# A change to a kernel

A Trainium2 kernel in Tile. Each change is traced through the code before it is run; then its result is given, and at the end why.

## The inputs

From the reference program:

~~~python
D_MODEL = 2048
BATCH = 1
SEQ = 512
DEPTH = 2
HEAD_DIM = 128
H_FOX = 6
H_DSA = 6
H_MEM = 4
D_FOX = H_FOX * HEAD_DIM
D_DSA = H_DSA * HEAD_DIM
D_MEMG = H_MEM * HEAD_DIM
D_MIX = D_FOX + D_DSA + D_MEMG
IDX_HEADS = 16
IDX_DIM = 64
INDEX_TOPK = 256
N_MEM = 256
Q_BLOCK = 128
ROPE_THETA = 10000.0
LN_EPS = 1e-5
ALPHA = (2 * DEPTH) ** 0.25
BETA = (8 * DEPTH) ** -0.25
NEG = -1e30
SPLITS = (
    D_FOX, D_FOX, D_FOX, D_FOX, H_FOX,
    D_DSA, D_DSA, D_DSA, D_DSA,
    IDX_HEADS * IDX_DIM, IDX_DIM, IDX_HEADS,
    D_MEMG, D_MEMG,
)
N_IN = sum(SPLITS)
kernel_name = "hybrid_fox_dsa_memory_deepnorm"
_drawn_inputs = setup_inputs
def setup_inputs(seed: int = 0) -> dict:
    key = jax.random.key(seed)
    ks = jax.random.split(key, 8)
    x = jax.random.normal(ks[0], (BATCH, SEQ, D_MODEL), jnp.float32)
    mem = jax.random.normal(ks[1], (BATCH, N_MEM, D_MODEL), jnp.float32)
    w_in = jax.random.normal(ks[2], (DEPTH, D_MODEL, N_IN), jnp.float32) * D_MODEL ** -0.5
    b_forget = 3.0 + 0.5 * jax.random.normal(ks[3], (DEPTH, H_FOX), jnp.float32)
    w_mem_kv = jax.random.normal(ks[4], (DEPTH, D_MODEL, 2 * D_MEMG), jnp.float32) * D_MODEL ** -0.5
    w_out = jax.random.normal(ks[5], (DEPTH, D_MIX, D_MODEL), jnp.float32) * (D_MIX ** -0.5) * BETA
    ln_gain = 1.0 + 0.05 * jax.random.normal(ks[6], (DEPTH, D_MODEL), jnp.float32)
    ln_bias = 0.02 * jax.random.normal(ks[7], (DEPTH, D_MODEL), jnp.float32)
    return {"x": x, "mem": mem, "w_in": w_in, "b_forget": b_forget, "w_mem_kv": w_mem_kv,
            "w_out": w_out, "ln_gain": ln_gain, "ln_bias": ln_bias}
def setup_inputs(seed=0):
    import zlib
    import numpy as np
    out = dict(_drawn_inputs(seed))
    spreads = {}
    factors = {'mem': 3.724, 'b_forget': 22.944, 'w_mem_kv': 3.653}
    for name, (base, spread) in spreads.items():
        noise = np.random.default_rng([zlib.crc32(name.encode()), seed]).standard_normal(out[name].shape)
        drawn = base * np.exp(spread * noise) if base else spread * noise
        out[name] = __import__('jax').numpy.asarray(drawn.astype(out[name].dtype))
    for name, factor in factors.items():
        out[name] = (out[name] * factor).astype(out[name].dtype)
    return out
~~~

## The kernel

This version passes the check below. Parts that the changes do not touch are left out, as marked.

~~~python
import math
from contextlib import ExitStack
import numpy as np
import concourse.bass as bass
import concourse.tile as tile
from concourse import mybir
from concourse._compat import with_exitstack
from concourse.masks import make_identity
F32 = mybir.dt.float32
F32R = mybir.dt.float32r
AF = mybir.ActivationFunctionType
ALU = mybir.AluOpType
AX = mybir.AxisListType
P = 128
DM = 2048
SEQ = 512
NMEM = 256
DEPTH = 2
KT = DM // P
HD = 128
H_FOX, H_DSA, H_MEM = 6, 6, 4
NH = H_FOX + H_DSA + H_MEM
IDX_HEADS, IDX_DIM = 16, 64
TOPK = 128
THETA = 10000.0
LN_EPS = 1e-5
ALPHA = (2 * DEPTH) ** 0.25
NEG = -1e30
TAKEN = -3e38
SCALE = HD ** -0.5
FQ, FK, FV, FG, FL = 0, 768, 1536, 2304, 3072
DQ, DK, DV, DG = 3078, 3846, 4614, 5382
IQ, IK, IW, MQ, MG = 6150, 7174, 7238, 7254, 7766
PACK = {0: (0, 0, 128), 1: (1, 0, 256), 2: (0, 128, 384), 3: (2, 0, 512)}
BANK_W = (512, 256, 512)
PT_PACK = {0: (0, 0), 1: (1, 0), 3: (1, 384), 2: (2, 0)}
PT_W = (512, 512, 256)
HEADS = (("f", 0), ("f", 4), ("f", 5), ("f", 1), ("d", 0), ("d", 1), ("f", 2), ("d", 2), ("d", 3),
         ("f", 3), ("d", 4), ("d", 5))
EARLY = 4
HEAD_CHUNKS = ([(c, h) for h in range(EARLY, H_FOX) for c in ("fq", "fk")]
               + [(c, h) for h in range(H_DSA) for c in ("dq", "dk")])
def head_number(key):
    return key[1] + {"f": 0, "d": H_FOX, "m": H_FOX + H_DSA}[key[0]]
OUT_GROUPS = ((12, 13, 14, 15), *(tuple(head_number(k) for k in HEADS[i:i + 4]) for i in (0, 4, 8)))
ORDER = [n for g in OUT_GROUPS for n in g]
PRODUCTS = {
    "P1": ("a", "A11", (0, 0), ((0, 0, 1), (0, 1, -1))),
    "P7": ("a", "S3", "T3", ((1, 1, -1),)),
    "Q4": ("a", "A22", "T4", ((1, 0, 1),)),
    "P2": ("b", "A12", (1, 0), ((0, 0, 1),)),
    "Q6": ("c", "S2", "T2", ((1, 0, -1),)),
    "Q5": ("c", "S1", "T1", ((1, 1, 1),)),
    "Q3": ("c", "S4", (1, 1), ((0, 1, 1),)),
}
OUT_ORDER = (("P1", 0), ("P1", 1), ("P7", 0), ("P7", 1), ("Q6", 0), ("Q6", 1), ("Q4", 0), ("Q4", 1),
             ("Q5", 0), ("Q5", 1), ("P2", 0), ("Q3", 0), ("P2", 1), ("Q3", 1))
PAIRS = 4
VALUES, GATES = 2, 5
VAL_FIRST = (("P1", 0), ("P1", 1), ("P7", 0), ("P7", 1), ("P2", 0), ("Q6", 0), ("Q6", 1), ("P2", 1),
             ("Q4", 0), ("Q4", 1))
VAL_SECOND = (("Q5", 0), ("Q5", 1), ("Q3", 0), ("Q3", 1))
VAL_CHAIN = {"P1": "d", "P7": "a", "Q6": "a", "Q4": "a", "P2": "b", "Q5": "c", "Q3": "c"}
VAL_OPENS = ("P1", "P7", "P2", "Q5")
VAL_ENDS = ("P1", "Q4", "P2", "Q3")
GROWN = {"Q6": ("P7", (0, 0)), "Q4": ("Q6", (1, 0))}
def layer_chunks(l):
    out = [("small", l, 0, None)]
    for j in range(8):
        out.append(("iq", l, j, IQ + j * P))
    for j in range(H_MEM):
        out += [("mq", l, j, MQ + j * HD), ("mg", l, j, MG + j * HD)]
    out += [("val", l, j, g) for j in range(2 * PAIRS) for g in range(4)]
    for h in range(EARLY, H_FOX):
        out += [("fq", l, h, FQ + h * HD), ("fk", l, h, FK + h * HD)]
    for h in range(H_DSA):
        out += [("dq", l, h, DQ + h * HD), ("dk", l, h, DK + h * HD)]
    for dc in range(4):
        for g in range(4):
            out.append(("out", l, dc, g))
    return out
def all_chunks():
    out = []
    for l in range(DEPTH):
        out += [("mv", l, 0, g) for g in range(4)]
        out += [("mk", l, j, j * HD) for j in range(H_MEM)]
        out += layer_chunks(l)
    return out
def stream():
    wall = all_chunks()
    where = {c: i for i, c in enumerate(wall)}
    out = []
    def product(kind, l, name, pair, gs=(0, 1)):
        right = PRODUCTS[name][2]
        for g in gs:
            if kind == "val" and name in GROWN:
                of, step = GROWN[name]
                src = ("grown", (of, where[kind, l, 2 * pair + step[1], 2 * step[0] + g]))
            elif isinstance(right, str):
                src = ("sum", (kind, l, right, pair, g))
            else:
                src = ("wall", where[kind, l, 2 * pair + right[1], 2 * right[0] + g])
            out.append(({"val": "vs"}.get(kind, kind), l, (name, pair), g, src))
    for i, c in enumerate(wall):
        kind, l, j = c[:3]
        if kind == "out":
            if c == ("out", l, 0, 0):
                for name, pair in OUT_ORDER:
                    product("out", l, name, pair)
        elif kind == "val":
            if c == ("val", l, 0, 0):
                for order in (VAL_FIRST, VAL_SECOND):
                    for pair in range(PAIRS):
                        for name, g in order:
                            product("val", l, name, pair, (g,))
        else:
            out.append((*c, ("wall", i)))
    return out
def value_columns(j):
    c = [np.arange(b, b + EARLY * HD) for b in (FQ, FK)]
    for starts in ({"f": FV, "d": DV}, {"f": FG, "d": DG}):
        c += [np.arange(HD) + starts[k] + h * HD for k, h in HEADS]
    c = np.concatenate(c)
    return c[j * 512:(j + 1) * 512]
def small_columns():
    c = np.zeros(P, np.int64)
    c[0:64] = np.arange(IK, IK + 64)
    c[64:96] = np.tile(np.arange(IW, IW + 16), 2)
    c[96:128] = np.resize(np.arange(FL, FL + H_FOX), 32)
    return c
@with_exitstack
def kernel_body(
    ctx: ExitStack,
    tc: tile.TileContext,
    wall: bass.AP,
    xt_in: bass.AP,
    x_in: bass.AP,
    memt_in: bass.AP,
    bf_in: bass.AP,
    gain: bass.AP,
    bias: bass.AP,
    gcol_in: bass.AP,
    tabs_in: bass.AP,
    out: bass.AP,
):
    nc = tc.nc
    consts = ctx.enter_context(tc.tile_pool(name="consts", bufs=1))
    raws = ctx.enter_context(tc.tile_pool(name="raws", bufs=3))
    whl = ctx.enter_context(tc.tile_pool(name="whl", bufs=4))
    slots = ctx.enter_context(tc.tile_pool(name="slots", bufs=71))
    tiny = ctx.enter_context(tc.tile_pool(name="tiny", bufs=3))
    psum = ctx.enter_context(tc.tile_pool(name="psum", bufs=8, space=bass.MemoryType.PSUM))
    dram = ctx.enter_context(tc.tile_pool(name="dram", bufs=1, space=bass.MemoryType.DRAM))
    ctx.enter_context(tc.manual_schedule())
    count = [0]
    def uid(name):
        count[0] += 1
        return f"{name}_{count[0]}"
    def slot(name, dt=F32, w=512):
        return slots.tile([P, w], dt, tag="s", name=uid(name))
    def bank(name):
        return psum.tile([P, 512], F32, tag="b", name=uid(name))
    def small(name, w, bufs=3):
        return tiny.tile([P, w], F32, tag=name, name=uid(name), bufs=bufs)
    def split(src, hi, lo):
        nc.scalar.activation(hi, src, AF.Copy)
        nc.vector.tensor_tensor(lo, src, hi.bitcast(F32), op=ALU.subtract)
    def product(ps, a, b, start, stop, more=False):
        (ah, al), (bh, bl) = a, b
        nc.tensor.matmul(ps, ah, bh, start=start, stop=False, skip_group_check=more)
        nc.tensor.matmul(ps, ah, bl, start=False, stop=False, skip_group_check=more)
        nc.tensor.matmul(ps, al, bh, start=False, stop=stop, skip_group_check=more)
    chunks = stream()
    raw, parts = {}, {}
    sums = {}
    grows = {}
    place = {c[:4]: i for i, c in enumerate(chunks)}
    for i, (kind, l, j, g, (how, key)) in enumerate(chunks):
        if how == "grown":
            grows[place[kind, l, (key[0], j[1]), g]] = i
    def load_w(i, pieces=1):
        if i < len(chunks) and chunks[i][4][0] != "grown":
            raw[i] = raws.tile([P, DM], F32, tag="raw", name=uid("raw"))
            w = DM // pieces
            kind, key = chunks[i][4]
            src = wall[key] if kind == "wall" else sums[key]
            for c in range(pieces):
                nc.sync.dma_start(raw[i][:, c * w:(c + 1) * w], src[:, c * w:(c + 1) * w])
                if i < 3 and c * 2 % pieces == 0:
                    load_mem(2 * i + c * 2 // pieces)
    def grow_w(i):
        if i in grows:
            n = grows[i]
            nc.gpsimd.dma_start(raw[n], wall[chunks[n][4][1][1]], accum_op=ALU.add,
                                max_dma_last_dim=4 * DM)
    def last_half(i):
        return i >= len(chunks) - 4
    def split_w(n, pieces=1, between=None):
        i, h = divmod(n, 2)
        if i < len(chunks):
            if last_half(i) and n < 2 * len(chunks) - 3:
                parts[n] = []
                for c in range(2):
                    hi, lo = slot("wh", F32R), slot("wl", F32R)
                    split(raw[i][:, h * 1024 + c * 512:h * 1024 + (c + 1) * 512], hi, lo)
                    parts[n].append((hi, lo))
                return
            hi = whl.tile([P, DM // 2], F32R, tag="whi", name=uid("whi"))
            lo = whl.tile([P, DM // 2], F32R, tag="wlo", name=uid("wlo"))
            w = DM // 2 // pieces
            for c in range(pieces):
                r = slice(c * w, (c + 1) * w)
                split(raw[i][:, h * 1024 + c * w:h * 1024 + (c + 1) * w], hi[:, r], lo[:, r])
                if between and c == 0:
                    between()
            parts[n] = (hi, lo)
            if last_half(i):
                parts[n] = [(hi[:, c:c + 512], lo[:, c:c + 512]) for c in (0, 512)]
            if h:
                t = raw.pop(i)
                if i in grows:
                    raw[grows[i]] = t
    mem_raw = {}
    def load_mem(j):
        mem_raw[j] = slot("memraw")
        nc.sync.dma_start(mem_raw[j], memt_in[:, j * 512:(j + 1) * 512])
    memT = {}
    def split_mem(j):
        hi, lo = slot("memh", F32R), slot("meml", F32R)
        split(mem_raw.pop(j), hi, lo)
        memT[j] = (hi, lo)
    xT = {}
    x_raw = {}
    def load_xt(k):
        x_raw[k] = slot("xraw")
        nc.sync.dma_start(x_raw[k], xt_in[:, k * 512:(k + 1) * 512])
    def split_x(k):
        hi, lo = slot("xh", F32R), slot("xl", F32R)
        split(x_raw.pop(k), hi, lo)
        xT[k] = (hi, lo)
    load_w(0, 4)
    load_w(1, 2)
    load_w(2, 2)
    load_mem(6)
    load_mem(7)
    ident = consts.tile([P, P], F32, name="ident")
    make_identity(nc, ident)
    warm = psum.tile([P, 512], F32, tag="b", name="warm")
    for n in range(18):
        nc.tensor.transpose(warm[:, (n % 4) * P:(n % 4 + 1) * P], ident, ident)
    mhalf = consts.tile([P, 1], F32, name="mhalf")
    nc.gpsimd.memset(mhalf, -0.5)
    tabs = consts.tile([P, 2, SEQ], F32, name="tabs")
    cos_d, sin_d = (tabs[:, i, :] for i in range(2))
    gcol = consts.tile([P, 2, KT], F32, name="gcol")
    bfc = consts.tile([P, DEPTH], F32, name="bfc")
    def load_tables():
        nc.sync.dma_start(bfc[96:96 + H_FOX, :], bf_in)
        nc.sync.dma_start(gcol.rearrange("p a b -> p (a b)"), gcol_in)
        nc.sync.dma_start(tabs.rearrange("p a b -> p (a b)"), tabs_in[:, :2 * SEQ])
    index_tabs = []
    def load_index_tables():
        for c in (2, 3):
            index_tabs.append(slot("tab"))
            nc.sync.dma_start(index_tabs[-1], tabs_in[:, c * SEQ:(c + 1) * SEQ])
# ... lines 266 to 269 left out
    def pool_waits():
        mark, seen = small("mark", 1), small("seen", 1)
        nc.vector.tensor_copy(mark, mhalf)
        nc.gpsimd.tensor_tensor(seen, mark, mhalf, op=ALU.mult)
    SUM_STEPS = {"T1": ((0, 0), (0, 1)), "T3": ((0, 1), (1, 1)), "T2": ("T1", (1, 1)),
                 "T4": ("T2", (1, 0))}
    def block(kind, l, pair, g, step):
        return wall[where[kind, l, 2 * pair + step[1], 2 * step[0] + g]]
    def add_weights(key, src):
        nc.gpsimd.dma_start(sums[key], src, accum_op=ALU.add, max_dma_last_dim=4 * DM)
    def weight_sums(kind, l, names, pairs):
        for name in names:
            for n, step in enumerate(SUM_STEPS[name]):
                for pair in pairs:
                    for g in range(2):
                        key = (kind, l, name, pair, g)
                        if isinstance(step, str):
                            src = sums[kind, l, step, pair, g]
                        else:
                            src = block(kind, l, pair, g, step)
                        if now[1] != "values":
# ... lines 291 to 293 left out
                        else:
                            sums[key] = dram.tile([P, DM], F32, name=uid("sum"))
                            nc.gpsimd.dma_start(sums[key], src)
                        yield
    def paced(gen, steps=2):
        n = 0
        for _ in gen:
            n += 1
            while now[1] == "kv":
                yield 1
            yield {"mem": 1, "heads": 1, "out": 3, "index": 1 + now[0]}.get(now[1], steps)
    def all_sums():
        for l in range(DEPTH):
            yield from paced(weight_sums("val", l, ("T3", "T1"), range(PAIRS)))
            while now != (l, "heads"):
                yield 1
            yield from paced(weight_sums("out", l, ("T3", "T1", "T2", "T4"), range(2)))
    crow_d = [dram.tile([H_FOX, SEQ], F32, name=f"crow{l}") for l in range(DEPTH)]
    v_d = {j: dram.tile([SEQ, 512], F32, name=f"v{j}") for j in range(2 * PAIRS)}
    x1_d = dram.tile([SEQ, DM], F32, name="x1")
    active = []
    now = (0, "index")
    before = []
    def begin(gen, wait=0, last=False, whole=False, but=None):
        active.append([wait, gen, last, whole, but])
    def tick(kind=None, half=False):
        for a in sorted(active, key=lambda a: a[2]):
            if half and a[3] or kind and a[4] == kind:
                continue
            if a[0] > 0:
                a[0] -= 1
                continue
            try:
                a[0] = (next(a[1]) or 1) - 1
            except StopIteration:
                active.remove(a)
    def run_all():
        while active:
            tick()
# ... lines 333 to 335 left out
    def gate(key, ps):
        t = slot("tanh")
        nc.scalar.activation(t, ps, AF.Tanh, scale=0.5)
        nc.vector.scalar_tensor_tensor(t, t, 1.0, ps, op0=ALU.add, op1=ALU.mult)
        gates[key] = t
    def heads_out(n, key, po):
        at = ORDER.index(n)
        kh, i, e = at // 8, at % 8 // 2, at % 2
        g = gates.pop(key)
        for t in range(2):
            if e == 0:
                ys[kh, t, i] = slot("y")
            c = slice(t * 256, (t + 1) * 256)
            nc.vector.scalar_tensor_tensor(ys[kh, t, i][:, e * 256:(e + 1) * 256], po[:, c], 0.5,
                                           g[:, c], op0=ALU.mult, op1=ALU.mult)
# ... lines 351 to 391 left out
    def rope(ps, cos, sin, pairs, rows, name):
        t1, t2 = slot(name), slot(name)
        nc.vector.tensor_tensor(t1[:rows], ps[:rows], cos[:rows], op=ALU.mult)
        for a, b, n in pairs:
            nc.vector.tensor_tensor(t2[a:a + n], ps[b:b + n], sin[b:b + n], op=ALU.mult)
        nc.vector.tensor_tensor(t1[:rows], t1[:rows], t2[:rows], op=ALU.add)
        return t1
    def index_rope(ps, rows, first, eng):
        t1, t2 = slot("rope"), slot("rope")
        cos_i, sin_i = index_tabs
        c = slice(first, SEQ)
        for a, b, n in QUARTERS[:rows // 32]:
            nc.scalar.activation(t2[a:a + n, c], ps[b:b + n, c], AF.Copy)
        nc.vector.tensor_tensor(t1[:rows, c], ps[:rows, c], cos_i[:rows, c], op=ALU.mult)
        nc.vector.tensor_tensor(t2[:rows, c], t2[:rows, c], sin_i[:rows, c], op=ALU.mult)
        eng.tensor_tensor(t1[:rows, c], t1[:rows, c], t2[:rows, c], op=ALU.subtract)
        return t1
    HALVES = ((0, 64, 64), (64, 0, 64))
    QUARTERS = ((0, 32, 32), (32, 0, 32), (64, 96, 32), (96, 64, 32))
    idx = {}
    forget = {}
    def small_work(l, sm):
# ... lines 414 to 427 left out
        yield 1
        nc.vector.tensor_scalar(d, e, 2.0, None, op0=ALU.add)
        nc.vector.reciprocal(d, d)
        nc.vector.tensor_tensor(s, e, d, op=ALU.mult)
        nc.vector.tensor_tensor(s2, s, s, op=ALU.mult)
        nc.vector.tensor_scalar(q, s2, 1.0 / 17, None, op0=ALU.mult)
        for n in (15, 13, 11, 9, 7, 5, 3):
            nc.vector.scalar_tensor_tensor(q, q, 1.0 / n, s2, op0=ALU.add, op1=ALU.mult)
            if n == 11:
                yield 1
        nc.vector.scalar_tensor_tensor(q, q, 1.0, s, op0=ALU.add, op1=ALU.mult)
        nc.vector.tensor_scalar(x, x, 0.0, None, op0=ALU.min)
        nc.vector.scalar_tensor_tensor(q, q, -2.0, x, op0=ALU.mult, op1=ALU.add)
        yield 2
        tp = bank("lft")
        for qb in range(4):
            nc.tensor.transpose(tp[:H_FOX, qb * P:(qb + 1) * P],
                                q[:, qb * H_FOX:(qb + 1) * H_FOX], ident)
        r = slice(0, H_FOX)
        ones, crow = slot("ones"), slot("crow")
        nc.gpsimd.memset(ones[r], 1.0)
        nc.vector.tensor_tensor_scan(crow[r], ones[r], tp[r], 0.0, op0=ALU.mult, op1=ALU.add)
        nc.gpsimd.dma_start(crow_d[l], crow[r])
        yield 3
        tp = bank("cqt")
        for qb in range(4):
            nc.tensor.transpose(tp[:, qb * H_FOX:(qb + 1) * H_FOX],
                                crow[r, qb * P:(qb + 1) * P], ident[r, r])
        cq = small("cq", w, bufs=2)
        nc.scalar.activation(cq, tp[:, :w], AF.Copy, scale=1 / SCALE)
        forget["cq"] = cq
    cks, biases = {}, {}
    def load_ck(l, h):
        cks[h] = slot("ck")
        nc.sync.dma_start(cks[h], bass.AP(tensor=crow_d[l].tensor, offset=crow_d[l].offset + h * SEQ,
                                          ap=[[0, P], [1, SEQ]]))
    def forget_bias(l, h):
        ck = cks.pop(h)
        bt = biases[h] = [slot("bt", w=w) for w in BANK_W]
        for qb in range(4):
            b, off, w = PACK[qb]
            c = qb * H_FOX + h
            nc.gpsimd.tensor_scalar(bt[b][:, off:off + w], ck[:, :w], -1 / SCALE,
                                    forget["cq"][:, c:c + 1], op0=ALU.mult, op1=ALU.add)
            d = bt[b][:, off + w - P:off + w]
            nc.gpsimd.affine_select(out=d, in_=d, compare_op=ALU.is_ge, fill=NEG, base=0,
                                    pattern=[[-1, P]], channel_multiplier=1)
        yield 1
    def index_scores(l):
# ... lines 477 to 479 left out
        for h in range(IDX_HEADS):
            st = idx.pop(("q", h))
            ps = [bank("ix") for _ in range(3)]
            for qb in (1, 2, 3):
# ... lines 484 to 487 left out
            for qb in (1, 2, 3):
# ... lines 489 to 493 left out
                if h == 0:
                    nc.vector.tensor_scalar(a, rel, wq, None, op0=ALU.mult)
                else:
                    nc.vector.scalar_tensor_tensor(a, rel, wq, a, op0=ALU.mult, op1=ALU.add)
            yield 1
        a0 = acc[0][:, 0:P]
        nc.gpsimd.memset(a0, 0.0)
        nc.gpsimd.affine_select(out=a0, in_=a0, compare_op=ALU.is_ge, fill=NEG, base=0,
                                pattern=[[-1, P]], channel_multiplier=1)
        for qb in (1, 2, 3):
            b, off, w = PACK[qb]
            d = acc[b][:, off + w - P:off + w]
            nc.gpsimd.affine_select(out=d, in_=d, compare_op=ALU.is_ge, fill=NEG, base=0,
                                    pattern=[[-1, P]], channel_multiplier=1)
        masks[l] = acc
    def top_keys(l):
        acc = masks[l]
        for qb in (1, 2, 3):
# ... lines 512 to 520 left out
            nc.vector.tensor_scalar(a, a, TAKEN / 2, NEG, op0=ALU.is_gt, op1=ALU.mult)
        chosen.add(l)
    def attend(l, kind, h):
        key = (kind, h)
        if kind == "f":
            bt = pr = biases.pop(h)
        q, k = qs.pop(key), ks.pop(key)
        ps = [bank("s") for _ in range(3)]
        for qb in (3, 1, 0, 2):
# ... lines 530 to 532 left out
        if kind == "d":
            assert l in chosen
            bt = masks[l]
            pr = [slot("pr", w=w) for w in BANK_W]
        nm, sums, rec = small("nm", 4), small("sums", 4), small("rec", 4)
        for qb in (3, 1, 0, 2):
            b, off, w = PACK[qb]
            c = slice(off, off + w)
            nc.vector.tensor_tensor_reduce(pr[b][:, c], ps[b][:, c], bt[b][:, c], -SCALE, -TAKEN,
                                           ALU.add, ALU.min, nm[:, qb:qb + 1])
        for qb in (3, 1, 0, 2):
            b, off, w = PACK[qb]
            nc.scalar.activation(pr[b][:, off:off + w], pr[b][:, off:off + w], AF.Exp,
                                 bias=nm[:, qb:qb + 1], scale=-1.0, accum_out=sums[:, qb:qb + 1])
        def probabilities():
            nc.vector.reciprocal(rec, sums)
            for qb in (3, 1, 0, 2):
                b, off, w = PACK[qb]
                nc.scalar.activation(pr[b][:, off:off + w], pr[b][:, off:off + w], AF.Copy,
                                     scale=rec[:, qb:qb + 1])
        before.append(probabilities)
        n = HEADS.index(key)
        load_head(("g", key), GATES + n // 4, n % 4)
        load_head(("v", key), VALUES + n // 4, n % 4)
        yield 2
        tp = [bank("pt") for _ in range(3)]
        for kt in range(4):
            tb, toff = PT_PACK[kt]
            for qb in range(kt, 4):
                b, off, w = PACK[qb]
                nc.tensor.transpose(tp[tb][:, toff + (qb - kt) * P:toff + (qb - kt + 1) * P],
                                    pr[b][:, off + kt * P:off + (kt + 1) * P], ident)
        pt = []
        for b in range(3):
            w = PT_W[b]
            if w == 512:
                hi, lo = slot("pth", F32R), slot("ptl", F32R)
            else:
                both = slot("pthl", F32R)
                hi, lo = both[:, :w], both[:, w:]
            split(tp[b][:, :w], hi, lo)
            pt.append((hi, lo))
        yield 1
        gate(key, turned(("g", key), "gt"))
        v = slot("vh", F32R), slot("vl", F32R)
        split(vraw.pop(("v", key)), *v)
        yield 1
        po = bank("po")
# ... lines 581 to 586 left out
    def operand(name, i, y):
        left[name, i] = slot("yh", F32R), slot("yl", F32R)
        split(y, *left[name, i])
    def early_operands():
        for i in range(4):
            operand("A11", i, ys[0, 0, i])
            if i % 2:
                yield 1
        yield 1
        for i in range(4):
            operand("S3", i, ys[0, 1, i])
            yield 2
    def first_difference(i):
        a, b = ys[0, 0, i], ys[0, 1, i]
        nc.vector.tensor_tensor(b, a, b, op=ALU.subtract)
    def late_operands():
        for i in range(4):
            t = ys.pop((0, 1, i))
            nc.vector.tensor_tensor(t, t, ys[1, 1, i], op=ALU.add)
            ys["S2", i] = t
            yield 1
            operand("S2", i, t)
            yield 1
        for i in range(4):
            operand("A22", i, ys.pop((1, 1, i)))
            yield 1
        for i in range(4):
            t = ys.pop((0, 0, i))
            nc.vector.tensor_tensor(t, t, ys["S2", i], op=ALU.subtract)
            operand("S1", i, t)
            yield 1
        for i in range(4):
            operand("A12", i, ys[1, 0, i])
            t = ys.pop((1, 0, i))
            nc.vector.tensor_tensor(t, t, ys.pop(("S2", i)), op=ALU.subtract)
            yield 1
            operand("S4", i, t)
            yield 1
    vx, vleft, vraw = {}, {}, {}
    def x_block(t, kh, i, e, part):
        return xT[8 * kh + 2 * i + e][part].bitcast(F32)[:, t * 256:(t + 1) * 256]
    def val_sum(name, i, terms, into=None):
        sums = {t: vx.get((t, i), into) for t, _, _ in terms if isinstance(t, str)}
        dst = vx[name, i] = into or slot("vx")
        for e in range(2):
            d = dst[:, e * 256:(e + 1) * 256]
            halves = [sums[t][:, e * 256:(e + 1) * 256] if isinstance(t, str)
                      else x_block(*t, i, e, h) for t, h, _ in terms]
            acc, signs = halves[0], [op for _, _, op in terms]
            for x, op in zip(halves[1:], signs[1:]):
                nc.vector.tensor_tensor(d, acc, x, op=op)
                acc = d
    def val_hi(name, i):
        hi, lo = vleft[name, i] = slot("vxh", F32R), slot("vxl", F32R)
        nc.scalar.activation(hi, vx[name, i], AF.Copy)
    def val_lo(name, i):
        hi, lo = vleft[name, i]
        nc.vector.tensor_tensor(lo, vx.pop((name, i)), hi.bitcast(F32), op=ALU.subtract)
    def val_operands():
        add, sub = ALU.add, ALU.subtract
        a11, a12, a21, a22 = (0, 0), (0, 1), (1, 0), (1, 1)
        for i in range(4):
            val_sum("S3", i, ((a11, 0, add), (a21, 0, sub), (a11, 1, add), (a21, 1, sub)))
            yield 1
        for i in range(4):
            val_hi("S3", i)
            val_sum("S2", i, (("S3", 0, add), (a22, 0, add), (a22, 1, add)))
            yield 1
            val_lo("S3", i)
            yield 1
        for i in range(4):
            hi, lo = vleft["S2", i] = slot("vxh", F32R), slot("vxl", F32R)
            nc.scalar.activation(hi, vx["S2", i], AF.Copy, scale=-1.0)
            yield 1
            nc.vector.scalar_tensor_tensor(lo, vx["S2", i], -1.0, hi.bitcast(F32),
                                           op0=ALU.mult, op1=ALU.subtract)
        yield from wait_for("P7")
        making.append("S1")
        for n in range(9):
            if n < 4:
                val_sum("S1", n, ((a11, 0, add), ("S2", 0, sub), (a11, 1, add)))
            elif n < 8:
                val_sum("S4", n - 4, ((a12, 0, add), ("S2", 0, sub), (a12, 1, add)),
                        vx.pop(("S2", n - 4)))
            yield 1
            if n == 4:
                yield from wait_for("Q6")
            if n:
                name, i = (("S1", n - 1), ("S4", n - 5))[n > 4]
                val_lo(name, i)
            if n < 8:
                val_hi(*(("S1", n), ("S4", n - 4))[n > 3])
# ... lines 679 to 681 left out
    def wait_for(name):
        while name not in val_done:
            yield 1
    def val_left(name, i, e, st):
        if name in ("A11", "A12", "A22"):
            t, kh = int(name[1]) - 1, int(name[2]) - 1
            c = t * 256 + st * P
            return tuple(a[:, c:c + P] for a in xT[8 * kh + 2 * i + e])
        c = e * 256 + st * P
        return tuple(a[:, c:c + P] for a in vleft[name, i])
    def val_out(name, pair, ps):
        if pair == PAIRS - 1:
            val_done.append(name)
            for k in [k for k in vleft if k[0] == PRODUCTS[name][1]]:
                del vleft[k]
        j = 2 * pair
        for st in range(2):
            m1, m7 = ("M1", pair, st), ("M7", pair, st)
            if name in ("P1", "P7"):
                d = vraw[m1 if name == "P1" else m7] = slot("vraw")
                nc.scalar.activation(d, ps[st], AF.Copy)
            elif name == "P2":
                d = slot("vraw")
                nc.vector.tensor_tensor(d, ps[st], vraw[m1], op=ALU.add)
                begin(store_v(d, (j, st)), 1)
            elif name == "Q6":
                d, e = slot("vraw"), vraw.pop(m7)
                nc.vector.scalar_tensor_tensor(d, ps[st], -1.0, vraw[m1], op0=ALU.mult,
                                               op1=ALU.subtract)
                nc.vector.tensor_tensor(e, e, d, op=ALU.add)
                begin(store_v(d, (j + 1, 2 + st)), 1)
                begin(store_v(e, (j + 1, st)), 1)
            elif name == "Q4":
                d = vraw.pop(m1)
                nc.vector.tensor_tensor(d, d, ps[st], op=ALU.add)
                begin(store_v(d, (j, 2 + st)), 1)
            else:
                d = slot("vraw")
                nc.scalar.activation(d, ps[st], AF.Copy)
                begin(store_v(d, (j + 1, st + 2 * (name == "Q5")), True), 1)
    stored = {}
    def store_v(t, key, add=False):
        stored[key] = stored.get(key, 0) + 1
        j, st = key
        to = v_d[j][st * P:(st + 1) * P, :]
        if add:
            nc.gpsimd.dma_start(to, t, accum_op=ALU.add)
        else:
            nc.gpsimd.dma_start(to, t)
        yield 1
    def load_head(key, j, c):
        assert all(stored[j, st] == 1 + j % 2 for st in range(4))
        t = vraw[key] = slot("vraw")
        nc.sync.dma_start(t.rearrange("p (s c) -> p s c", s=4),
                          v_d[j].rearrange("(s p) c -> p s c", s=4)[:, :, c * HD:(c + 1) * HD])
    def turned(key, name):
        t = vraw.pop(key)
        tp = bank(name)
        for st in range(4):
            nc.tensor.transpose(tp[:, st * P:(st + 1) * P], t[:, st * P:(st + 1) * P], ident)
        return tp
    def load_qk(h):
        for j in range(2):
            load_head(("qk"[j], h), j, h)
    def qk_head(h):
        for name, to in (("q", qs), ("k", ks)):
            tp = turned((name, h), "qk")
            hi, lo = slot("qh", F32R), slot("ql", F32R)
            split(tp, hi, lo)
            to["f", h] = (hi, lo)
            yield 1
    z, stats = {}, {}
    def load_res(l, st, dc):
        z[st, dc] = slot("z")
        src = x_in if l == 0 else x1_d
        nc.gpsimd.dma_start(z[st, dc], src[st * P:(st + 1) * P, dc * 512:(dc + 1) * 512])
    def norm_stats(st):
        mv, rs = small("mv", 2, bufs=4), small("rs", 1, bufs=4)
        nc.vector.bn_aggr(mv, stats.pop(st).rearrange("p (a b) -> p a b", a=8))
        nc.vector.tensor_scalar(rs, mv[:, 1:2], LN_EPS, None, op0=ALU.add)
        nc.gpsimd.tensor_tensor(rs, rs, mhalf, op=ALU.pow)
        return mv, rs
    rows = {}
    def load_row(l, c, eng):
        for name, src in (("g", gain), ("b", bias)):
            t = rows[name, c] = slot("row")
            eng.dma_start(t, bass.AP(tensor=src.tensor, offset=src.offset + l * DM + c * 512,
                                     ap=[[0, P], [1, 512]]))
    def load_rows(l):
        for c in range(4):
            load_row(l, c, nc.gpsimd)
    def normalise(st, c, mv, rs):
        nc.vector.tensor_scalar(z[st, c], z[st, c], mv[:, 0:1], rs, op0=ALU.subtract, op1=ALU.mult)
    def next_x():
        ms = [norm_stats(st) for st in range(4)]
        for c in range(4):
            for st in range(4):
                normalise(st, c, *ms[st])
            yield 1
        for k in range(KT):
            c, o = divmod(k, 4)
            tp = bank("xt")
            for st in range(4):
                nc.tensor.transpose(tp[:, st * P:(st + 1) * P], z[st, c][:, o * P:(o + 1) * P], ident)
            xf, hi, lo = slot("xf"), slot("xh", F32R), slot("xl", F32R)
            nc.scalar.activation(xf, tp, AF.Identity, bias=gcol[:, 1, k:k + 1],
                                 scale=gcol[:, 0, k:k + 1])
            nc.scalar.activation(hi, xf, AF.Copy)
            eng = nc.gpsimd if k % 2 else nc.vector
            eng.tensor_tensor(lo, xf, hi.bitcast(F32), op=ALU.subtract)
            xT[k] = (hi, lo)
            if k % 2:
                yield 1
        for c in range(4):
            for st in range(4):
                nc.gpsimd.dma_start(x1_d[st * P:(st + 1) * P, c * 512:(c + 1) * 512], z.pop((st, c)))
                if st % 2:
                    yield 1
    def residual_rows(l):
        tiles = [(st, c) for c in range(4) for st in range(4)]
        t = {}
        for n in range(len(tiles) + 1):
            if n:
                st, c = tiles[n - 1]
                d = t.pop(n - 1)
                nc.vector.tensor_tensor(d, d, rows["g", c], op=ALU.mult)
                nc.vector.tensor_tensor(d, d, rows["b", c], op=ALU.add)
                nc.gpsimd.dma_start(x1_d[st * P:(st + 1) * P, c * 512:(c + 1) * 512], d)
                if st == 3:
                    del rows["g", c], rows["b", c]
            if n < len(tiles):
                st, c = tiles[n]
                if st == 0:
                    load_row(l - 1, c, nc.sync)
                t[n] = slot("z")
                nc.sync.dma_start(t[n], x1_d[st * P:(st + 1) * P, c * 512:(c + 1) * 512])
            yield 2
    terms = {}
    def residual(st, dc, ps, sign=1, c=slice(0, 512), last=False):
        t = z[st, dc][:, c]
        op = ALU.add if sign > 0 else ALU.subtract
        if (st, dc) not in terms:
            terms[st, dc] = True
            nc.vector.scalar_tensor_tensor(t, t, ALPHA, ps, op0=ALU.mult, op1=op)
        else:
            nc.vector.tensor_tensor(t, t, ps, op=op)
        if last:
            if st not in stats:
                stats[st] = small("stats", 8 * 6, bufs=4)
            for e in range(c.start // 256, c.stop // 256):
                o = 6 * (2 * dc + e)
                nc.vector.bn_stats(stats[st][:, o:o + 6], z[st, dc][:, e * 256:(e + 1) * 256])
    def bias_rows(st):
        nc.gpsimd.dma_start(out[st * P:(st + 1) * P, :],
                            bass.AP(tensor=bias.tensor, offset=bias.offset + (DEPTH - 1) * DM,
                                    ap=[[0, P], [1, DM]]))
    def finish(st):
        mv, rs = norm_stats(st)
        nmr = small("nmr", 1)
        nc.vector.tensor_scalar(nmr, mv[:, 0:1], rs, -1.0, op0=ALU.mult, op1=ALU.mult)
        for c in range(4):
            yield 1
            t = z.pop((st, c))
            nc.scalar.activation(t, t, AF.Identity, bias=nmr, scale=rs)
            nc.vector.tensor_tensor(t, t, rows["g", c], op=ALU.mult)
            nc.gpsimd.dma_start(out[st * P:(st + 1) * P, c * 512:(c + 1) * 512], t,
                                accum_op=ALU.add)
    def finish_at_once(st):
        mv, rs = norm_stats(st)
        t = [z.pop((st, c)) for c in range(4)]
        for n in range(6):
            if n < 4:
                nc.vector.scalar_tensor_tensor(t[n], t[n], mv[:, 0:1], rows["g", n],
                                               op0=ALU.subtract, op1=ALU.mult)
            if n > 1:
                c = n - 2
                nc.vector.scalar_tensor_tensor(t[c], t[c], rs, rows["b", c], op0=ALU.mult,
                                               op1=ALU.add)
                nc.sync.dma_start(out[st * P:(st + 1) * P, c * 512:(c + 1) * 512], t[c])
    out_ps, chains, kept = {}, {}, []
    RES_LOADS = {0: [(st, dc) for dc in (0, 1) for st in (0, 1)],
                 1: [(st, dc) for dc in (2, 3) for st in (0, 1)], 2: [(2, 1), (3, 1)],
                 3: [(2, 3), (3, 3)], 4: [(2, 0), (3, 0)], 5: [(2, 2), (3, 2)]}
    def rows_product(ps, st, some, start, stop, more=False, c=slice(0, 512)):
        for k, (y, e, w) in enumerate(some):
            r = slice(e * 256 + st * P, e * 256 + (st + 1) * P)
            product(ps[:, c], tuple(a[:, r] for a in y), tuple(a[:, c] for a in w),
                    start and k == 0, stop and k == len(some) - 1, more)
    def weight_cols(n, kk):
        return tuple(a[:, kk * P:(kk + 1) * P] for a in parts[n])
    first = {l: min(i for i, c in enumerate(chunks) if c[1] == l) for l in range(DEPTH)}
    for i, (kind, l, j, col, _) in enumerate(chunks):
        late = last_half(i)
        if kind == "out":
            step = OUT_ORDER.index(j)
            name, pair = j
            chain, aname, _, targets = PRODUCTS[name]
            opens = name in ("P1", "P2", "Q6")
            if col == 0:
                if opens:
# ... lines 882 to 892 left out
                if opens:
                    chains[VAL_CHAIN[name], pair] = [bank("v"), bank("v")]
            zs = chains[VAL_CHAIN[name], pair]
        elif kind == "mv":
            if col == 0:
                out_ps = {m: bank("v") for m in range(2)}
        else:
            ps = bank("c")
        for h in range(2):
            n = 2 * i + h
            if h == 0 and i > 0:
                grow_w(i)
                load_w(i + 2)
                if 2 <= i < 6:
                    for k in range(4 * i - 8, 4 * i - 4):
                        load_xt(k)
                elif i == 7:
                    load_tables()
            if n < 6:
                split_mem(n + 2)
            split_w(n + 3)
            for k in range(2 * n - 20, 2 * n - 18) if n < 16 else range(12, 16) if n == 16 else ():
                if k >= 0:
                    split_x(k)
            if kind == "out" and late:
                for e, w in enumerate(parts[n]):
                    kept.append((left[aname, 2 * col + h], e, w))
                    rows_product(zs[0], 0, kept[-1:], len(kept) == 1, h == col == e == 1, not opens)
                if h == col == 1:
                    residual(0, (2, 3)[name == "Q3"], zs[0], last=True)
                if len(kept) == 16:
                    finish_at_once(0)
                    rows_product(chains["b", 1][1], 1, kept[:8], True, True)
                    residual(1, 2, chains["b", 1][1], last=True)
                    for c in (0, 256):
                        ps = bank("z")
                        c = slice(c, c + 256)
                        rows_product(ps, 1, kept[8:], True, True, c=c)
                        residual(1, 3, ps[:, c], 1, c, True)
                    finish_at_once(1)
            elif kind == "out":
                for st in range(2):
                    for e in range(2):
                        r = slice(e * 256 + st * P, e * 256 + (st + 1) * P)
                        product(zs[st], tuple(a[:, r] for a in left[aname, 2 * col + h]),
                                tuple(a[:, e * 512:(e + 1) * 512] for a in parts[n]),
                                opens and col == h == e == 0,
                                col == h == e == 1, not opens)
            elif kind == "vs":
                for st in range(2):
                    for e in range(2):
                        product(zs[st], val_left(aname, 2 * col + h, e, st),
                                tuple(a[:, e * 512:(e + 1) * 512] for a in parts[n]),
                                opens and col == h == e == 0, col == h == e == 1, not opens)
            elif kind == "mv":
                for m in range(2):
# ... lines 949 to 954 left out
            elif kind == "mk":
                for kk in range(8):
# ... lines 957 to 959 left out
                    product(ps[:, :256], weight_cols(n, kk), tuple(a[:, c:c + 256] for a in m),
                            k == 0, k == KT - 1)
            else:
                cols = slice(P if kind == "iq" else 0, SEQ)
                for kk in range(8):
                    k = 8 * h + kk
                    product(ps[:, cols], weight_cols(n, kk), tuple(a[:, cols] for a in xT[k]),
                            k == 0, k == KT - 1)
            del parts[n]
            if h == 0:
                while before:
                    before.pop(0)()
                tick(kind, kind in ("out", "vs"))
        while before:
            before.pop(0)()
        if kind == "mk":
            t = slot("kmem", F32R)
            split(ps[:, :256], t[:, 0:256], t[:, 256:512])
            kmem[l, j] = t
            if j == 3:
                load_index_tables()
        elif kind == "mv" and col == 3:
            vmem[l] = []
            for m in range(2):
# ... lines 984 to 986 left out
        elif kind in ("mq", "fq", "fk"):
            hi, lo = slot("qh", F32R), slot("ql", F32R)
            split(ps, hi, lo)
            (ks if kind == "fk" else qs)[kind[0], j] = (hi, lo)
        elif kind in ("dq", "dk"):
            t = rope(ps, cos_d, sin_d, HALVES, P, "rope")
            hi, lo = slot("qh", F32R), slot("ql", F32R)
            split(t, hi, lo)
            (ks if kind == "dk" else qs)["d", j] = (hi, lo)
        elif kind == "mg":
            gate(("m", j), ps)
        elif kind == "vs":
            if col == 1:
                val_out(name, pair, zs)
                if name in VAL_ENDS:
                    del chains[VAL_CHAIN[name], pair], zs
        elif kind == "small":
            sm = slot("sm")
            nc.scalar.activation(sm, ps, AF.Copy)
            r = slice(96, 96 + H_FOX)
            nc.scalar.activation(sm[r], ps[r], AF.Identity, bias=bfc[r, l:l + 1])
            t = index_rope(ps, 64, 0, nc.vector)
# ... lines 1009 to 1017 left out
        elif kind == "iq":
            t = index_rope(ps, P, P, nc.gpsimd)
            for e in range(2):
                s = slot("iqs", F32R)
                r, o = (slice(0, 64), slice(64, 128)) if e == 0 else (slice(64, 128), slice(0, 64))
                c = slice(P, SEQ)
                nc.scalar.activation(s[r, c], t[r, c], AF.Copy)
                nc.vector.tensor_tensor(s[o, c], t[r, c], s.bitcast(F32)[r, c], op=ALU.subtract)
# ... lines 1026 to 1032 left out
        if kind in ("fk", "dk"):
            begin(attend(l, kind[0], j), 1 + ((kind, j) in (("dk", 0), ("dk", 2), ("dk", 4))), whole=True)
        if kind == "mv" and l > 0:
            now = (l, "kv")
        if kind == "small":
# ... lines 1038 to 1112 left out
    def one(half):
        inv = (THETA ** (-np.arange(half, dtype=np.float64) / half)).astype(np.float32)
        ang = (np.arange(SEQ, dtype=np.float32)[None, :] * inv[:, None]).astype(np.float32)
        ang = ang.astype(np.float64)
        return np.cos(ang).astype(np.float32), np.sin(ang).astype(np.float32)
# ... lines 1118 to 1124 left out
def kernel(x, mem, w_in, b_forget, w_mem_kv, w_out, ln_gain, ln_bias):
# ... lines 1126 to 1132 left out
    for i, (kind, l, j, col) in enumerate(chunks):
# ... lines 1134 to 1162 left out
    args = [nc.dram_tensor(f"in_{n}_dram", a.shape, mybir.dt.from_np(a.dtype), kind="ExternalInput").ap()
            for n, a in arrays.items()]
    args.append(nc.dram_tensor("out_0_dram", (SEQ, DM), F32, kind="ExternalOutput").ap())
# ... lines 1166 to 1170 left out
~~~

## The check

Each version is built for the chip and then run in the instruction-level simulator with its race detector on. The run must end, and the outputs must be finite and agree with the reference within bounds. A version can fail by a data race, a semaphore race, a deadlock, NaN or inf, wrong values, a read of memory that it has not written, or a refusal by the build. The simulator fills memory that was never written with NaN and refuses most reads of bytes that still belong to an earlier tile. Tile gives a tile its slot at its first write; tiles of one tag take their slots in the order in which the code first writes them, while other ready work may be reordered; a deadlock over slots is found when the kernel is built.

## Change 1, to the kernel above

~~~diff
--- before.py
+++ after.py
@@ -64,6 +64,7 @@
 VAL_OPENS = ("P1", "P7", "P2", "Q5")
 VAL_ENDS = ("P1", "Q4", "P2", "Q3")
 GROWN = {"Q6": ("P7", (0, 0)), "Q4": ("Q6", (1, 0))}
+ADD_STEPS = 5
 def layer_chunks(l):
     out = [("small", l, 0, None)]
     for j in range(8):
@@ -145,9 +146,9 @@
 ):
     nc = tc.nc
     consts = ctx.enter_context(tc.tile_pool(name="consts", bufs=1))
-    raws = ctx.enter_context(tc.tile_pool(name="raws", bufs=3))
+    raws = ctx.enter_context(tc.tile_pool(name="raws", bufs=4))
     whl = ctx.enter_context(tc.tile_pool(name="whl", bufs=4))
-    slots = ctx.enter_context(tc.tile_pool(name="slots", bufs=71))
+    slots = ctx.enter_context(tc.tile_pool(name="slots", bufs=67))
     tiny = ctx.enter_context(tc.tile_pool(name="tiny", bufs=3))
     psum = ctx.enter_context(tc.tile_pool(name="psum", bufs=8, space=bass.MemoryType.PSUM))
     dram = ctx.enter_context(tc.tile_pool(name="dram", bufs=1, space=bass.MemoryType.DRAM))
@@ -173,11 +174,14 @@
     chunks = stream()
     raw, parts = {}, {}
     sums = {}
-    grows = {}
+    grows, lends, kept_raw = {}, {}, {}
     place = {c[:4]: i for i, c in enumerate(chunks)}
     for i, (kind, l, j, g, (how, key)) in enumerate(chunks):
         if how == "grown":
             grows[place[kind, l, (key[0], j[1]), g]] = i
+            if j[0] == "Q4":
+                lends[place[kind, l, ("P2", j[1]), g]] = i
+    lent = {i: n for n, i in lends.items()}
     def load_w(i, pieces=1):
         if i < len(chunks) and chunks[i][4][0] != "grown":
             raw[i] = raws.tile([P, DM], F32, tag="raw", name=uid("raw"))
@@ -189,10 +193,17 @@
                 if i < 3 and c * 2 % pieces == 0:
                     load_mem(2 * i + c * 2 // pieces)
     def grow_w(i):
-        if i in grows:
+        if i in grows and grows[i] not in lent:
             n = grows[i]
             nc.gpsimd.dma_start(raw[n], wall[chunks[n][4][1][1]], accum_op=ALU.add,
                                 max_dma_last_dim=4 * DM)
+    def add_w(n):
+        i, h = divmod(n + ADD_STEPS, 2)
+        if i in lent:
+            r = slice(h * 1024, (h + 1) * 1024)
+            nc.vector.tensor_tensor(raw[i][:, r], raw[i][:, r], kept_raw[lent[i]][:, r], op=ALU.add)
+            if h:
+                del kept_raw[lent[i]]
     def last_half(i):
         return i >= len(chunks) - 4
     def split_w(n, pieces=1, between=None):
@@ -220,6 +231,8 @@
                 t = raw.pop(i)
                 if i in grows:
                     raw[grows[i]] = t
+                if i in lends:
+                    kept_raw[i] = t
     mem_raw = {}
     def load_mem(j):
         mem_raw[j] = slot("memraw")
@@ -551,10 +564,11 @@
                 nc.scalar.activation(pr[b][:, off:off + w], pr[b][:, off:off + w], AF.Copy,
                                      scale=rec[:, qb:qb + 1])
         before.append(probabilities)
+        yield 1
         n = HEADS.index(key)
         load_head(("g", key), GATES + n // 4, n % 4)
         load_head(("v", key), VALUES + n // 4, n % 4)
-        yield 2
+        yield 1
         tp = [bank("pt") for _ in range(3)]
         for kt in range(4):
             tb, toff = PT_PACK[kt]
@@ -654,6 +668,7 @@
             yield 1
             val_lo("S3", i)
             yield 1
+        yield 3
         for i in range(4):
             hi, lo = vleft["S2", i] = slot("vxh", F32R), slot("vxl", F32R)
             nc.scalar.activation(hi, vx["S2", i], AF.Copy, scale=-1.0)
@@ -773,6 +788,8 @@
     def normalise(st, c, mv, rs):
         nc.vector.tensor_scalar(z[st, c], z[st, c], mv[:, 0:1], rs, op0=ALU.subtract, op1=ALU.mult)
     def next_x():
+        def store(st, c):
+            nc.gpsimd.dma_start(x1_d[st * P:(st + 1) * P, c * 512:(c + 1) * 512], z.pop((st, c)))
         ms = [norm_stats(st) for st in range(4)]
         for c in range(4):
             for st in range(4):
@@ -791,12 +808,13 @@
             eng.tensor_tensor(lo, xf, hi.bitcast(F32), op=ALU.subtract)
             xT[k] = (hi, lo)
             if k % 2:
+                for st in (o - 1, o) if c else ():
+                    store(st, c - 1)
                 yield 1
-        for c in range(4):
-            for st in range(4):
-                nc.gpsimd.dma_start(x1_d[st * P:(st + 1) * P, c * 512:(c + 1) * 512], z.pop((st, c)))
-                if st % 2:
-                    yield 1
+        for st in range(4):
+            store(st, 3)
+            if st % 2:
+                yield 1
     def residual_rows(l):
         tiles = [(st, c) for c in range(4) for st in range(4)]
         t = {}
@@ -911,6 +929,7 @@
             if n < 6:
                 split_mem(n + 2)
             split_w(n + 3)
+            add_w(n)
             for k in range(2 * n - 20, 2 * n - 18) if n < 16 else range(12, 16) if n == 16 else ():
                 if k >= 0:
                     split_x(k)
~~~

### Trace

1. The diff, hunk by hunk.
 - `ADD_STEPS = 5`: a look-ahead, counted in half chunks.
 - Pools: `raws` goes from 3 to 4 buffers of [128, 2048] fp32, and `slots` from 71 to 67 of [128, 512].
 - `lends`: a map from a P2 chunk to the Q4 chunk of the same pair and g; `lent` is its inverse, and `kept_raw` maps a P2 chunk to its raw tile.
 - `grow_w`: skips the gpsimd accumulate DMA for Q4. New `add_w`: an in-place VectorE add on half of a raw tile.
 - `split_w`: keeps P2's raw tile in `kept_raw`.
 - `attend`: `yield 2` becomes a `yield 1` before the two `load_head` calls and one after.
 - `val_operands`: gains `yield 3` before the S2 operands.
 - `next_x`: the stores of z to `x1_d` move into the transpose loop.
 - Main loop: `add_w(n)` after `split_w(n + 3)`.

2. Space. Per partition, one more raw tile costs 2048 × 4 = 8192 bytes. Four fewer slots return 4 × 512 × 4 = 8192 bytes. The net change is zero, so the allocation total is unchanged.

3. Is the lent block the right one? Q4 is grown with step (1, 0): `where[kind, l, 2 * pair + step[1], 2 * step[0] + g]` gives column block 2·pair and row 2 + g. P2 has right (1, 0), and its `("wall", where[kind, l, 2 * pair + right[1], 2 * right[0] + g])` gives the same pair of numbers. `place` is keyed by `c[:4]`, where the kind is already "vs", and the loop's `kind` is "vs" too, so the lookup resolves. P2's raw tile is fp32 and `split` only reads it; hi and lo are separate tiles. The operand is the same fp32 block that the DMA used to add.

4. Trips for one pair. Number its chunks P1_0=0, P1_1=1, P7_0=2, P7_1=3, P2_0=4, Q6_0=5, Q6_1=6, P2_1=7, Q4_0=8, Q4_1=9. The second half of chunk c is split at n = 2c − 2.
 - `kept_raw[4]` is set at n=6 and `raw[8]` at n=8, when Q6_0's second half is split.
 - `add_w` treats half n+5. Halves 16 and 17 come at n=11 and n=12. Both tiles exist by then.
 - Halves 16 and 17 are split at n=13 and n=14, two steps after their add.
 - For Q4_1, `raw[9]` is set at n=10 and `kept_raw[7]` at n=12. Inside n=12 the split of half 15 precedes `add_w`, and half 18 is first needed at n=13. Half 19 is added at n=14, then `del`. Splits follow at n=15 and n=16.
 The tightest margin is one half chunk, and no KeyError arises.

5. Does the add overwrite data still wanted as Q6? Q6_0's halves are split at n=7 and n=8, and the add starts at n=11. The products use `parts`, not raw. The Q6 growth itself still runs: `grow_w(2)` has `grows[2] = 5`, which is not in `lent`, so the (0, 0) block is added as before. `grow_w(5)` has `grows[5] = 8`, which is in `lent`, so the block is added once, not twice. The values agree.

6. Legality of the new instruction. `nc.vector.tensor_tensor(raw[i][:, r], raw[i][:, r], kept_raw[lent[i]][:, r], op=ALU.add)` has fp32 [128, 1024] operands in SBUF, all starting at partition 0. The Trainium skill's VectorE page ties hangs to two SBUF inputs that start in different quadrants; these do not. It also warns that the same-engine DRAIN does not order a read after a write. Here ScalarE's split also reads the sum. All of these are tile accesses, for which Tile generates the waits.

7. Could four raw slots deadlock? Loads are issued at n = 2c − 4, before that step's split.
 - n=0: P1_1 and P7_0 live. n=2: P7_0 and P7_1. n=4: P7_0, P7_1, P2_0.
 - n=10: loading P2_1 makes P7_0, P7_1, P2_0, P2_1, which is four. Both P1 tiles had their last read by n=0.
 - P2_0 ends at n=12, P7_0 and P2_1 at n=14, P7_1 at n=16.
 - n=16: the next pair's first load finds only P7_1 live.
 Strict rotation also works: the next P1_0 takes P7_0's slot (free after n=14), the next P1_1 takes P7_1's (after n=16, load at n=18). The peak is exactly four, and no slot's release depends on an instruction behind the waiting load.

8. `next_x` stores. At k = 4c + 1 and 4c + 3, with c > 0, `(o - 1, o)` is (0, 1) then (2, 3), so all four z tiles of c − 1 are stored. Their transposes were issued for k = 4(c − 1) to 4c − 1, already past. Group c = 3 is stored after the loop. Each tile is popped once and each region of `x1_d` is written once. Later readers of `x1_d` go through a Tile DRAM tile, so they depend on the DMA. These stores come earlier than before, so a reader gains no new way to precede them.

9. Slots in `next_x`. Before, all 16 z tiles stayed through the whole transpose loop while xT grew to 32. Now at k=12 only groups 2 and 3 remain, 8 tiles, beside 26 xT tiles. At the end of the loop 4 z tiles stand beside 32. The old peak falls by more than the four slots removed.

10. `attend`. `tick` sets the wait to the yielded number minus one, so `yield 2` spanned two ticks, and 1 + 1 spans two as well. The loads go out one tick later; `turned` on the g tile still comes after a further yield, and then v is split. The `stored` assert only gets easier. Two vraw slots per head are held for one tick less.

11. `val_operands`: does the delay make S2 late for Q6? Counted in resumes, the last S3 lo is made at 12; `yield 3` at 13 moves the S2 work to 16 through 20. Q6_1's second half needs S2[3]. S3[3] is wanted by P7_1's second half, three chunks earlier. If each chunk had two ticks and the generator began as late as possible, six ticks would not cover the eight resumes. The start of this generator is among the lines left out, so lateness is not shown. S1 and S4 wait for P7 and Q6 of the last pair, and are not moved. The delay holds back eight operand slots, consistent with the smaller pool.

12. Does 67 suffice everywhere? The full live count at the values and heads phases rests on lines left out of `index_scores`, `mem_head`, `late_operands` and the generator starts. The total cannot be formed. The printed hunks lower holdings in three places and raise none in the `slots` pool.

13. Weighing. The riskiest new access is the VectorE add into `raw[8]` and `raw[9]`; it is closed by `kept_raw[i] = t` at n=6 and n=12 and by the splits two steps later. No certain fault appears. What remains is a possible slot deadlock with 67 buffers, or S2 being late, both behind unseen lines. The forecast is a pass, with deadlock next.

Verdict before the run: it passes the check (chance of passing: 76 in 100).

### Result

The version passed the check.

## Why change 1 passed

A near version deadlocked:

~~~text
DeadlockException: Deadlock detected!
Tile xl_1930_9267 (needed by I-9270, InstTensorTensor from kernel.py::805) is waiting for a slot of tag 's' of pool 'slots' (bufs=67); all of that tag's slots are held by kmem_1914_9204, memh_1761_8511, memh_1768_8549, memh_1780_8601, memh_1787_8639, memh_1796_8685, memh_1806_8729, memh_1813_8773, memh_1820_8811, meml_1762_8512, meml_1769_8550, meml_1781_8602, meml_1788_8640, meml_1797_8686, meml_1807_8730, meml_1814_8774, meml_1821_8812, vh_1888_9093, vh_1890_9097, vl_1889_9094, vl_1891_9098, xf_1928_9265, xh_1848_8943, xh_1852_8954, xh_1859_8983, xh_1863_8994, xh_1869_9021, xh_1873_9032, xh_ [cut]
[cut]
~~~

From that version to this one:

~~~diff
--- before.py
+++ after.py
@@ -565,8 +565,9 @@
                                      scale=rec[:, qb:qb + 1])
         before.append(probabilities)
+        yield 1
         n = HEADS.index(key)
         load_head(("g", key), GATES + n // 4, n % 4)
         load_head(("v", key), VALUES + n // 4, n % 4)
-        yield 2
+        yield 1
         tp = [bank("pt") for _ in range(3)]
         for kt in range(4):
@@ -788,4 +789,6 @@
         nc.vector.tensor_scalar(z[st, c], z[st, c], mv[:, 0:1], rs, op0=ALU.subtract, op1=ALU.mult)
     def next_x():
+        def store(st, c):
+            nc.gpsimd.dma_start(x1_d[st * P:(st + 1) * P, c * 512:(c + 1) * 512], z.pop((st, c)))
         ms = [norm_stats(st) for st in range(4)]
         for c in range(4):
@@ -806,10 +809,11 @@
             xT[k] = (hi, lo)
             if k % 2:
+                for st in (o - 1, o) if c else ():
+                    store(st, c - 1)
                 yield 1
-        for c in range(4):
-            for st in range(4):
-                nc.gpsimd.dma_start(x1_d[st * P:(st + 1) * P, c * 512:(c + 1) * 512], z.pop((st, c)))
-                if st % 2:
-                    yield 1
+        for st in range(4):
+            store(st, 3)
+            if st % 2:
+                yield 1
     def residual_rows(l):
         tiles = [(st, c) for c in range(4) for st in range(4)]
~~~

The place most likely to break is the `slots` pool, now 67, while `next_x` builds the next layer's xT. It fills 32 xT tiles, and each z tile holds its slot until its store to `x1_d`, past its last transpose.

The near version kept all sixteen until after the loop. It stalled at `xl_1930_9267`, written by an `InstTensorTensor`, which fits `eng.tensor_tensor(lo, xf, hi.bitcast(F32), ...)`. The z stores that would free slots stood later in the code than this allocation.

The printed part of the message names 8 `memh`, 8 `meml`, 4 `vh`/`vl` and one `kmem`: 21. With 16 z, 32 xT and one xf that makes 70, above 67. The list is cut before any z, but the near version's code pops no z until after the loop, and a stall at k = 14 fits exactly: 21 + 16 z + 29 xT + one xf = 67.

The passing version runs `store(st, c - 1)` inside the loop, when `k % 2` and c > 0. Group c − 1 was last transposed at k = 4c − 1, so its z may be popped. Before the stores at k = 15, six z tiles remain: 21 + 6 + 32 + 1 = 60.

The rule comes from the check's statement and the message: tiles of one tag take their slots at their first write, in code order. Under `tc.manual_schedule()` GpSimd also keeps the near version's z stores behind its own `lo` write at k = 15. The `attend` hunk also differs; no run separates its share.

On a chip. No chip run of this version is shown, and a pass in the simulator leaves that open.

The trace in hindsight. The forecast was right. Step 9 decided it: at k = 12, 8 z tiles beside 26 xT tiles, and 4 beside 32 at the loop's end; both recount correctly, and the drop exceeds four slots. It did not see that without the early stores 67 was too few. One detail is false: step 12 counts `late_operands` among the functions with lines left out, but it is printed whole. Steps 11 and 12 rested on left-out lines (the generator's start, the live totals); the pass settles both doubts for the simulator: S2 is not late, and 67 slots suffice.

To carry over. When a change shrinks a slot pool, find the loop where old tiles wait for a release placed after new tiles of the same tag are first written, and count both at its last trip.
